# A change to a kernel

A Trainium2 kernel in raw Bass. Each change is traced through the code before it is run; then its result is given, and at the end why.

## The inputs

From the reference program:

~~~python
D_MODEL = 1024
BATCH = 1
SEQ = 2048
DEPTH = 2
DEC_BATCH = 1
DEC_SEQ = 64
PAST_LEN = 2048
CHUNK = 64
N_A_LAYERS = DEPTH // 2
N_B_LAYERS = DEPTH - N_A_LAYERS
D_RNN = D_MODEL
GATE_BLOCK = 256
N_GATE_BLOCKS = D_RNN // GATE_BLOCK
CONV_W = 4
LRU_C = 8.0
HEAD_DIM = 64
N_HEADS = D_MODEL // HEAD_DIM
N_KV = 2
GROUP = N_HEADS // N_KV
WINDOW = 128
WIN_CHUNKS = WINDOW // CHUNK
EPS = 1e-6
NEG = -1e30
kernel_name = "yoco_rglru_swa_sink_stream_step"
_drawn_inputs = setup_inputs
def setup_inputs(seed: int = 0) -> dict:
    key = jax.random.key(seed)
    ks = jax.random.split(key, 32)
    f32 = jnp.float32
    nrm = lambda k, shape, scale: jax.random.normal(k, shape, f32) * scale
    u = jax.random.uniform(ks[14], (N_A_LAYERS, D_RNN), f32, 0.9, 0.999)
    return {
        "x_prompt": nrm(ks[0], (BATCH, SEQ, D_MODEL), 1.0),
        "x_sample": nrm(ks[1], (DEC_BATCH, DEC_SEQ, D_MODEL), 1.0),
        "state_conv": nrm(ks[2], (N_A_LAYERS, DEC_BATCH, CONV_W - 1, D_RNN), 1.0),
        "state_rglru": nrm(ks[3], (N_A_LAYERS, DEC_BATCH, D_RNN), 0.5),
        "cache_k_win": nrm(ks[4], (DEC_BATCH, WINDOW, N_KV, HEAD_DIM), 1.0),
        "cache_v_win": nrm(ks[5], (DEC_BATCH, WINDOW, N_KV, HEAD_DIM), 1.0),
        "norm_a": 1.0 + nrm(ks[6], (N_A_LAYERS, D_MODEL), 0.02),
        "w_in_a": nrm(ks[7], (N_A_LAYERS, D_MODEL, 2 * D_RNN), D_MODEL ** -0.5),
        "conv_w": nrm(ks[8], (N_A_LAYERS, CONV_W, D_RNN), CONV_W ** -0.5),
        "conv_b": nrm(ks[9], (N_A_LAYERS, D_RNN), 0.02),
        "w_gate_x": nrm(ks[10], (N_A_LAYERS, N_GATE_BLOCKS, GATE_BLOCK, GATE_BLOCK), GATE_BLOCK ** -0.5),
        "b_gate_x": nrm(ks[11], (N_A_LAYERS, D_RNN), 0.02),
        "w_gate_a": nrm(ks[12], (N_A_LAYERS, N_GATE_BLOCKS, GATE_BLOCK, GATE_BLOCK), GATE_BLOCK ** -0.5),
        "b_gate_a": nrm(ks[13], (N_A_LAYERS, D_RNN), 0.02),
        "lru_lambda": jnp.log(u) - jnp.log1p(-u),
        "w_out_a": nrm(ks[15], (N_A_LAYERS, D_RNN, D_MODEL), D_RNN ** -0.5),
        "norm_kv": 1.0 + nrm(ks[16], (D_MODEL,), 0.02),
        "w_kv": nrm(ks[17], (D_MODEL, 2 * N_KV * HEAD_DIM), D_MODEL ** -0.5),
        "k_norm": 1.0 + nrm(ks[18], (HEAD_DIM,), 0.02),
        "norm_b": 1.0 + nrm(ks[19], (N_B_LAYERS, D_MODEL), 0.02),
        "w_in_b": nrm(ks[20], (N_B_LAYERS, D_MODEL, 2 * N_HEADS * HEAD_DIM), D_MODEL ** -0.5),
        "q_norm": 1.0 + nrm(ks[21], (N_B_LAYERS, HEAD_DIM), 0.02),
        "sinks": nrm(ks[22], (N_B_LAYERS, N_HEADS), 0.5),
        "w_out_b": nrm(ks[23], (N_B_LAYERS, N_HEADS * HEAD_DIM, D_MODEL), (N_HEADS * HEAD_DIM) ** -0.5),
    }
def setup_inputs(seed=0):
    import zlib
    import numpy as np
    out = dict(_drawn_inputs(seed))
    spreads = {}
    factors = {'b_gate_x': 7.186,
     'b_gate_a': 8.0,
     'norm_kv': 2.853,
     'k_norm': 2.835,
     'norm_b': 8.0,
     'q_norm': 8.0,
     'sinks': 8.0}
    for name, (base, spread) in spreads.items():
        noise = np.random.default_rng([zlib.crc32(name.encode()), seed]).standard_normal(out[name].shape)
        drawn = base * np.exp(spread * noise) if base else spread * noise
        out[name] = __import__('jax').numpy.asarray(drawn.astype(out[name].dtype))
    for name, factor in factors.items():
        out[name] = (out[name] * factor).astype(out[name].dtype)
    return out
~~~

## The kernel

This version passes the check below. Parts that the changes do not touch are left out, as marked.

~~~python
from contextlib import ExitStack
import concourse.bass as bass
from concourse import mybir
from concourse.alu_op_type import AluOpType as ALU
F32 = mybir.dt.float32
F32R = mybir.dt.float32r
ACT = mybir.ActivationFunctionType
AX = mybir.AxisListType
P = 128
D = 1024
NB = D // P
SAMPLE = 64
# ... lines 13 to 15 left out
CHUNK = 64
HEAD = 64
# ... lines 18 to 20 left out
PT = 352
PN = TOTAL // PT
RT = 264
RN = TOTAL // RT
AT = 256
AN = PROMPT // AT
# ... lines 27 to 38 left out
def need(eng, sem, value):
    if isinstance(value, int) and value <= 0:
        return
    eng.wait_ge(sem, value)
# ... lines 43 to 54 left out
def build(nc, A):
    stack = ExitStack()
    with stack:
        def sem(name):
            return stack.enter_context(nc.semaphore(name))
# ... lines 60 to 71 left out
        ident = sb("ident", [P, P])
# ... lines 73 to 85 left out
        banks = [stack.enter_context(nc.psum_tensor(f"bank{i}", [P, 512], F32)) for i in range(4, 8)]
        s_banks = stack.enter_context(nc.psum_tensor("s_banks", [P, 4, 512], F32))
        bank = [s_banks[:, i, :] for i in range(4)] + [b[:, :] for b in banks]
# ... lines 89 to 111 left out
        def project_memory(tag, heads):
            with ExitStack() as own:
# ... lines 114 to 116 left out
                m.banks = [bank[(0 if heads else 4) + i] for i in range(4)]
                m.sum_bank = bank[4 if heads else 0]
# ... lines 119 to 190 left out
        r.m2_done = sem("r_m2_done")
        r.ix_done = sem("r_ix_done")
        r.mult_done = sem("r_mult_done")
        r.bx_done = sem("r_bx_done")
        r.scan_done = sem("r_scan_done")
        r.h_kept = sem("r_h_kept")
        r.y_done = sem("r_y_done")
        r.y_high = sem("r_y_high")
        r.y_low = sem("r_y_low")
        r.out_done = sem("r_out_done")
        r.resid_done = sem("r_resid_done")
        r.x1_high = sem("r_x1_high")
        r.x1_low = sem("r_x1_low")
        r.sq_done = sem("r_sq_done")
        r.sq_added = sem("r_sq_added")
        r.kv_mm = sem("r_kv_mm")
        r.ms_done = sem("r_ms_done")
        r.std_done = sem("r_std_done")
        r.rstd_done = sem("r_rstd_done")
        r.kv_read = sem("r_kv_read")
        r.k2_done = sem("r_k2_done")
        r.kms_done = sem("r_kms_done")
        r.kstd_done = sem("r_kstd_done")
        r.krec_done = sem("r_krec_done")
        r.k_done = sem("r_k_done")
        r.v_stored = sem("r_v_stored")
        r.k_stored = sem("r_k_stored")
        r.x1_free = sem("r_x1_free")
        b1 = project_memory("b1", True)
        b1.first_weights, b1.next_units = False, 8
        b1.source, b1.dst, b1.unit, b1.gain, b1.phase = A["x1"], (A["qn"], A["sgb"]), U_B1, G_B, 2
        mid.close()
        with ExitStack() as own:
            b = tensors(own)
            m = Parts()
            m.y_hi = [b(f"m_y_hi{i}", [P, NB, AT + SAMPLE], F32R) for i in range(2)]
            m.y_lo = [b(f"m_y_lo{i}", [P, NB, AT + SAMPLE], F32R) for i in range(2)]
            m.xres = b("m_xres", [P, 2, AT + SAMPLE])
            m.out = b("m_out", [P, 2, AT + SAMPLE])
            m.pt_a = b("m_pt_a", [P, 512])
            m.nmax = b("m_nmax", [P, 2, 4])
            m.nm = b("m_nm", [P, 2, 4])
            m.sm = b("m_sm", [P, 2, 4])
            m.es = b("m_es", [P, 2, 4])
            m.den = b("m_den", [P, 2, 4])
            m.dsum = b("m_dsum", [P, 2, 4])
            m.rden = b("m_rden", [P, 2, 4])
            used = (4 * NB + 4) * (AT + SAMPLE) + 512 + 7 * 8
            b("m_gap", [P, 2 * SLOTS_B * D - used])
# ... lines 240 to 249 stand in the diff
        m.xres_loaded, m.stored = sems("m_xres_loaded", 2), sems("m_stored", 2)
        m.k_scaled = sem("m_k_scaled")
        m.s_done = sem("m_s_done")
        m.max_done = sem("m_max_done")
        m.nm_done = sem("m_nm_done")
        m.sm_done = sem("m_sm_done")
        m.exp_done = sem("m_exp_done")
        m.es_done = sem("m_es_done")
        m.dsum_done = sem("m_dsum_done")
        m.rden_done = sem("m_rden_done")
        m.p_done = sem("m_p_done")
        m.t_done = sem("m_t_done")
        m.pta_done = sem("m_pta_done")
        m.ptb_done = sem("m_ptb_done")
        m.pv_done = sem("m_pv_done")
        m.y_done = sem("m_y_done")
        m.y_high = sem("m_y_high")
        m.y_low = sem("m_y_low")
        m.vt_done = sem("m_vt_done")
        m.va_done = sem("m_va_done")
        m.vb_done = sem("m_vb_done")
        m.out_done = sem("m_out_done")
        m.added = sem("m_added")
        m.p_zero = sem("m_p_zero")
        m.v_zero = sem("m_v_zero")
        three = ((0, 0), (0, 1), (1, 0))
        def nothing(s, j):
            pass
        def load_input(eng, m, s, blk):
            nx = m.x.shape[1]
            need(eng, m.x_lo, NB * s + blk + 1 - nx)
            need(eng, m.sq_done, NB * s + blk + 1 - nx)
            eng.dma_start(m.x[:, blk % nx, :], m.source.rearrange("(b p) t -> p b t", p=P)[:, blk, cols(s * PT, PT)])\
               .then_inc(m.x_loaded[blk % nx], 16)
        def high_input(eng, m, s, par, blk):
            nx, n = m.x.shape[1], NB * s + blk
            eng.wait_ge(m.x_loaded[blk % nx], 16 * ((NB // nx) * s + blk // nx + 1))
            if blk == 0:
                need(eng, m.proj_done, 2 * NB * (s - 1))
            nc.scalar.activation(m.hi[par][:, blk, :], m.x[:, blk % nx, :], ACT.Copy,
                                 scale=vec[:, m.gain, blk:blk + 1]).then_inc(m.x_hi, 1)
            need(eng, m.sq_added, n)
            nc.scalar.activation(m.sq[:, 0, :], m.x[:, blk % nx, :], ACT.Square).then_inc(m.sq_done, 1)
        def low_input(eng, m, s, par, blk):
            nx, n = m.x.shape[1], NB * s + blk
            eng.wait_ge(m.x_hi, n + 1)
            nc.vector.scalar_tensor_tensor(out=m.lo[par][:, blk, :], in0=m.x[:, blk % nx, :],
                                           scalar=vec[:, m.gain, blk:blk + 1], in1=m.hi[par][:, blk, :].bitcast(F32),
                                           op0=ALU.mult, op1=ALU.subtract).then_inc(m.x_lo, 1)
            eng.wait_ge(m.sq_done, n + 1)
            if blk == 0:
                need(eng, m.ms_done, s)
                nc.vector.tensor_copy(m.acc[:, 0, :], m.sq[:, 0, :]).then_inc(m.sq_added, 1)
            else:
                eng.wait_ge(m.sq_added, n)
                nc.vector.tensor_tensor(m.acc[:, 0, :], m.acc[:, 0, :], m.sq[:, 0, :], ALU.add)\
                  .then_inc(m.sq_added, 1)
        def run_project(eng, m, body):
            if m.first_weights:
                body(0, 0)
            body(1, 1)
            with eng.Fori(0, (PN - 2) // 2) as i:
                body(i * 2 + 2, 0)
                body(i * 2 + 3, 1)
            body(PN, PN % 2)
        def project_sync(eng, m, starts):
            def body(s, par):
                for j in range(2 * NB):
                    if isinstance(s, int) and s == PN and j in starts:
                        starts[j]()
                    if known(s, 0, PN - 1) and j < NB:
                        load_input(eng, m, s, j)
                    if known(s, 1, PN):
                        t = s - 1
                        if j >= NB:
                            eng.wait_ge(m.silu_done, NB * t + j - NB + 1)
                        elif m.heads:
                            eng.wait_ge(m.q_normed, NB * t + j + 1)
# ... lines 328 to 336 left out
        def project_scalar(eng, m, after):
            def body(s, par):
# ... lines 339 to 344 left out
                for j in range(2 * NB):
# ... lines 346 to 356 left out
                    if known(s, 1, PN):
                        if m.heads and 2 <= j < NB + 2:
# ... lines 359 to 361 left out
                            nc.scalar.activation(m.qstd[:, :], bank[5 + q % 2][:, 0:PT], ACT.Sqrt,
                                                 scale=1.0 / HEAD, bias=eps[:, 0:1]).then_inc(m.qstd_done, 1)
# ... lines 364 to 374 left out
        def decays(eng):
# ... lines 376 to 384 left out
            step(nc.vector.tensor_tensor(z, e, tmp, ALU.mult))
            step(nc.vector.tensor_tensor(z2, z, z, ALU.mult))
            step(nc.vector.memset(acc, 1.0 / (2 * LW_TERMS + 1)))
            for k in range(LW_TERMS - 1, -1, -1):
                step(nc.vector.tensor_tensor(acc, acc, z2, ALU.mult))
                step(nc.vector.tensor_scalar(acc, acc, 1.0 / (2 * k + 1), None, ALU.add))
            step(nc.vector.tensor_tensor(acc, acc, z, ALU.mult))
            step(nc.vector.tensor_scalar(tmp, vec[:, LAM, :], -1.0, 0.0, ALU.mult, ALU.max))
            step(nc.vector.scalar_tensor_tensor(out=tmp, in0=acc, scalar=2.0, in1=tmp, op0=ALU.mult, op1=ALU.add))
            nc.vector.tensor_scalar(neg_decay[:, :], tmp, -4.0, None, ALU.mult)
            nc.vector.tensor_scalar(decay[:, :], tmp, 4.0, None, ALU.mult).then_inc(lw_step, 1)
        def project_vector(eng, m, after):
            def norm_head(t, q):
# ... lines 398 to 401 left out
                nc.vector.tensor_tensor(m.out[:, place(q), :], m.q[:, q % 4, :], m.qstd[:, :], ALU.mult)\
# ... lines 403 to 413 left out
            def body(s, par):
# ... lines 415 to 418 left out
                for j in range(2 * NB):
                    if known(s, 1, PN):
# ... lines 421 to 435 left out
                        nc.vector.tensor_tensor(dst, m.banks[j % 4][:, 0:PT], m.std[:, :], ALU.mult)\
# ... lines 437 to 440 left out
            def branch(s, t, j):
# ... lines 442 to 445 left out
                for w0, o, width in parts:
                    op = nc.vector.tensor_tensor(m.xb[:, q, w0 + HALO:w0 + HALO + width], m.banks[j % 4][:, o:o + width],
                                                 m.std[:, o:o + width], ALU.mult)
# ... lines 449 to 459 left out
                for tap in range(CONV):
                    if tap:
                        eng.wait_ge(m.conv_step, base + len(parts) * tap)
                    for w0, o, width in parts:
                        x = m.xb[:, q, w0 + tap:w0 + tap + width]
                        out = m.out[:, place(j), o:o + width]
                        if tap == 0:
                            op = nc.vector.tensor_scalar(out, x, vec[:, CW, j:j + 1], vec[:, CB, j:j + 1],
                                                         ALU.mult, ALU.add)
                        else:
                            op = nc.vector.scalar_tensor_tensor(out=out, in0=x, scalar=vec[:, CW + tap, j:j + 1],
                                                                in1=out, op0=ALU.mult, op1=ALU.add)
# ... lines 472 to 481 left out
        def project_tensor(eng, m, after):
            def head_sum(t, q):
                eng.wait_ge(m.q2_done, NB * t + q + 1)
                need(eng, m.qstd_done, NB * t + q - 1)
                nc.tensor.matmul(bank[5 + q % 2][:, 0:PT], head_ones[:, :], m.q2[:, q % 2, :], start=True, stop=True)\
                  .then_inc(m.qms_done, 1)
            def body(s, par):
# ... lines 489 to 491 left out
                for j in range(2 * NB):
# ... lines 493 to 495 left out
                    for n, (kt, (pw, px)) in enumerate((kt, q) for kt in range(NB) for q in three):
# ... lines 497 to 499 left out
                        mm = nc.tensor.matmul(m.banks[j % 4][:, 0:PT], w[pw][:, kt * P:(kt + 1) * P], x[:, kt, :],
                                              start=(n == 0), stop=(n == 3 * NB - 1))
                    mm.then_inc(m.proj_done, 1)
# ... lines 503 to 524 left out
        def high_part(eng, u, freed=None, count=0):
# ... lines 526 to 586 left out
        def run_recurrent(eng, turn, last, after=None):
# ... lines 588 to 598 left out
        def queries_inputs(s, g):
            at = {(RN, 2): (0,), (RN, 3): (1, 2), (RN + 1, 0): (3, 4), (RN + 1, 1): (5, 6, 7)}
            return at.get((s, g), ()) if isinstance(s, int) else ()
# ... lines 602 to 688 left out
        def recurrent_vector(eng):
# ... lines 690 to 694 left out
            def one_minus(s, par, g):
                n, q = NG * s + g, g % 2
                eng.wait_ge(r.a2_done, n + 1)
                nc.vector.scalar_tensor_tensor(out=r.th[:, q, :, :], in0=r.tr[:, q, :, :], scalar=1.0,
                                               in1=r.th[:, q, :, :], op0=ALU.add, op1=ALU.mult).then_inc(r.m2_done, 1)
            def gated_input(s, par, g):
                n, q = NG * s + g, g % 2
                eng.wait_ge(r.gates_read, 4 * n + 4)
                nc.vector.scalar_tensor_tensor(out=r.ti[:, q, :, :], in0=r.ti[:, q, :, :], scalar=1.0,
                                               in1=r.xc[:, g, :, :], op0=ALU.add, op1=ALU.mult).then_inc(r.ix_done, 1)
            def scan(s, par, g):
# ... lines 706 to 709 left out
                for blk in range(2):
                    c = 2 * g + blk
                    if first:
                        nc.vector.tensor_tensor_scan(r.th[:, q, blk, 0:SAMPLE], r.a[:, q, blk, 0:SAMPLE],
                                                     r.ti[:, q, blk, 0:SAMPLE], vec[:, H0, c:c + 1],
                                                     ALU.mult, ALU.add)
                        i = nc.vector.tensor_tensor_scan(r.th[:, q, blk, SAMPLE:RT], r.a[:, q, blk, SAMPLE:RT],
                                                         r.ti[:, q, blk, SAMPLE:RT], 0.0, ALU.mult, ALU.add)
                    else:
                        i = nc.vector.tensor_tensor_scan(r.th[:, q, blk, :], r.a[:, q, blk, :], r.ti[:, q, blk, :],
                                                         h_last[:, c:c + 1], ALU.mult, ALU.add)
# ... lines 721 to 730 left out
            def residual(pair, q):
# ... lines 732 to 735 left out
                nc.vector.tensor_tensor(r.x1[:, q, :], bank[4 + q][:, 0:RT], r.x1[:, q, :], ALU.add)\
# ... lines 737 to 739 left out
                nc.vector.tensor_scalar(r.x1_hi[:, q, :], r.x1[:, q, :], vec[:, G_KV, blk:blk + 1], None, ALU.mult)\
                  .then_inc(r.x1_high, 1)
                need(eng, r.sq_added, mth - 1)
                nc.vector.tensor_tensor(r.sq[:, q, :], r.x1[:, q, :], r.x1[:, q, :], ALU.mult).then_inc(r.sq_done, 1)
                eng.wait_ge(r.x1_high, mth + 1)
                nc.vector.scalar_tensor_tensor(out=r.x1_lo[:, q, :], in0=r.x1[:, q, :],
                                               scalar=vec[:, G_KV, blk:blk + 1], in1=r.x1_hi[:, q, :].bitcast(F32),
                                               op0=ALU.mult, op1=ALU.subtract).then_inc(r.x1_low, 1)
# ... lines 748 to 757 left out
            def tail_read(t):
# ... lines 759 to 764 left out
                nc.vector.tensor_tensor(r.k[:, :], bank[6][:, 0:RT], r.rstd[:, :], ALU.mult).then_inc(r.kv_read, 1)
                need(eng, r.v_stored, 16 * t)
                nc.vector.tensor_tensor(r.v[:, :], bank[7][:, 0:RT], r.rstd[:, :], ALU.mult).then_inc(r.kv_read, 1)
                eng.wait_ge(r.kv_read, 2 * t + 1)
                need(eng, r.kms_done, t)
                nc.vector.tensor_tensor(r.k2[:, :], r.k[:, :], r.k[:, :], ALU.mult).then_inc(r.k2_done, 1)
            def tail_norm(t):
# ... lines 772 to 774 left out
                nc.vector.scalar_tensor_tensor(out=r.k[:, :], in0=r.k[:, :], scalar=vec[:, KN, 0:1], in1=r.std[:, :],
                                               op0=ALU.mult, op1=ALU.mult).then_inc(r.k_done, 1)
# ... lines 777 to 811 left out
        def recurrent_scalar(eng):
# ... lines 813 to 816 left out
            def gates(s, g):
                n, q = NG * s + g, g % 2
                need(eng, r.scan_done, 2 * (n - 1))
                for mat, dst in enumerate((r.ti, r.tr)):
                    for blk in range(2):
                        c = 2 * g + blk
                        eng.wait_ge(r.gates_done, 4 * n + 2 * mat + blk + 1)
                        nc.scalar.activation(dst[:, q, blk, :], bank[2 * mat + blk][:, 0:RT], ACT.Tanh, scale=0.5,
# ... lines 825 to 837 left out
            def turn(s, par, g):
# ... lines 839 to 843 left out
                if known(s, 2, RN + 1) and g == 2:
                    eng.wait_ge(r.ms_done, t + 1)
                    need(eng, r.k_done, t)
                    nc.scalar.activation(r.std[:, :], bank[5][:, 0:RT], ACT.Sqrt, scale=1.0 / D,
                                         bias=eps[:, 0:1]).then_inc(r.std_done, 1)
                if known(s, 2, RN + 1) and g == 3:
                    eng.wait_ge(r.rstd_done, t + 1)
                    eng.wait_ge(r.kms_done, t + 1)
                    nc.scalar.activation(r.std[:, :], bank[5][:, 0:RT], ACT.Sqrt, scale=1.0 / HEAD,
# ... lines 853 to 865 left out
        def recurrent_gpsimd(eng):
# ... lines 867 to 872 left out
            def output(s, par, g):
# ... lines 874 to 876 left out
                nc.gpsimd.tensor_tensor(r.th[:, q, :, :], r.th[:, q, :, :], r.sg[:, q, :, :], ALU.mult)\
# ... lines 878 to 882 left out
            def scan_input(s, par, g):
# ... lines 884 to 886 left out
                nc.gpsimd.tensor_tensor(r.ti[:, q, :, :], r.ti[:, q, :, :], r.th[:, q, :, :], ALU.mult)\
# ... lines 888 to 907 left out
        def recurrent_tensor(eng):
            def gates(s, g):
# ... lines 910 to 913 left out
                for mat in range(2):
                    for ob in range(2):
                        need(eng, r.gates_read, 4 * (n - 1) + 2 * mat + ob + 1)
                        for i, (kt, (pw, px)) in enumerate((kt, c) for kt in range(2) for c in three):
                            at = (mat * 2 + kt) * 2 * P + ob * P
                            mm = nc.tensor.matmul(bank[2 * mat + ob][:, 0:RT], w[pw][:, at:at + P],
                                                  x[px][:, q, kt, :], start=(i == 0), stop=(i == 5))
                        mm.then_inc(r.gates_done, 1)
            def kv(t, blk):
# ... lines 923 to 927 left out
                for o in range(2):
                    w = slot(UNITS_GATE + o)
                    for i, (pw, px) in enumerate(three):
                        mm = nc.tensor.matmul(bank[6 + o][:, 0:RT], w[pw][:, blk * P:(blk + 1) * P],
                                              (r.x1_hi, r.x1_lo)[px][:, blk % 2, :],
                                              start=(blk == 0 and i == 0), stop=(blk == NB - 1 and i == 2))
                mm.then_inc(r.kv_mm, 1)
            def out(t, tp, blk):
# ... lines 936 to 945 left out
                for i, (kt, (pw, px)) in enumerate((kt, c) for kt in range(NB) for c in three):
                    mm = nc.tensor.matmul(bank[4 + blk % 2][:, 0:RT], w[pw][:, kt * P:(kt + 1) * P],
                                          (r.y_hi, r.y_lo)[px][tp][:, kt, :], start=(i == 0), stop=(i == 3 * NB - 1))
                mm.then_inc(r.out_done, 1)
            def token_sum(t):
                eng.wait_ge(r.sq_added, NB * (t + 1))
                eng.wait_ge(r.resid_done, NB * (t + 1))
                nc.tensor.matmul(bank[5][:, 0:RT], ones[:, :], r.acc[:, :], start=True, stop=True)\
                  .then_inc(r.ms_done, 1)
            def key_sum(t, last):
# ... lines 956 to 958 left out
                nc.tensor.matmul(bank[5][:, 0:RT], head_ones[:, :], r.k2[:, :], start=True, stop=True)\
# ... lines 960 to 993 left out
        k_src = A["k"].rearrange("(n d) t -> d n t", d=HEAD)
        k0_src = A["k0"].rearrange("(n d) t -> d n t", d=HEAD)
# ... lines 996 to 1007 left out
        def out_bank(ts, blk):
            return bank[6] if isinstance(ts, int) and ts == AN and blk % 2 else bank[7]
# ... lines 1010 to 1013 left out
        def attention_sync(eng):
            def tile(s, par, parts=range(4)):
                done = m.tile_loaded[par]
                if isinstance(s, int) and s == 0:
                    eng.dma_start(m.q[0][:, 0, :, :], q_src[:, :, 0:SAMPLE]).then_inc(done, 16)
                    for e in range(2):
                        half = m.k[0][e * HEAD:(e + 1) * HEAD, :, :]
                        eng.dma_start(half[:, :, 0:WINDOW], k0_src).then_inc(done, 16)
                        eng.dma_start(half[:, :, WINDOW:WINDOW + SAMPLE], k_src[:, :, 0:SAMPLE]).then_inc(done, 16)
                    eng.dma_start(m.vt[0][:, 0:WINDOW], A["v0"]).then_inc(done, 16)
                    eng.dma_start(m.vt[0][:, WINDOW:WINDOW + SAMPLE], A["v"][:, 0:SAMPLE]).then_inc(done, 16)
                    return
                at = (s - 1) * AT + SAMPLE
# ... lines 1027 to 1029 left out
                w0, width = (WINDOW, AT) if first else (0, WINDOW + AT)
                for part in parts:
                    if part == 0:
                        for e in range(2):
                            eng.dma_start(m.k[par][e * HEAD:(e + 1) * HEAD, :, w0:w0 + width],
                                          k_src[:, :, cols(at - WINDOW + w0, width)]).then_inc(done, 16)
                    if part == 1:
                        eng.dma_start(m.vt[par][:, w0:w0 + width], A["v"][:, cols(at - WINDOW + w0, width)])\
                           .then_inc(done, 16)
                    for j in ((), (0,), (1, 2), (3,))[part]:
                        eng.dma_start(m.q[par][:, j, :, :], q_src[:, :, cols(at + j * CHUNK, CHUNK)])\
                           .then_inc(done, 16)
            def tile_gate(s, par):
                if isinstance(s, int) and s == 0:
                    eng.dma_start(m.sg[0][:, :, 0:SAMPLE], sgb_src[:, :, 0:SAMPLE]).then_inc(m.sg_loaded[0], 16)
                else:
                    eng.dma_start(m.sg[par][:, :, :], sgb_src[:, :, cols((s - 1) * AT + SAMPLE, AT)])\
# ... lines 1047 to 1064 left out
            def load_residual(ts, blk):
                nth = NB * (ts - 1) + blk
                need(eng, m.added, nth - 1)
                eng.dma_start(m.xres[:, blk % 2, 0:AT], x1_dst[:, blk, cols((ts - 1) * AT + SAMPLE, AT)])\
                   .then_inc(m.xres_loaded[blk % 2], 16)
            project_sync(eng, b1, {0: start})
            eng.wait_ge(b1.proj_done, 2 * NB * PN)
            tile_gate(0, 0)
            tile_gate(1, 1)
            run_attention(eng, body)
            load_residual(AN - 1, 6)
            load_residual(AN - 1, 7)
            for blk in range(NB):
                need(eng, m.added, NB * (AN - 1) + blk - 1)
                eng.dma_start(m.xres[:, blk % 2, 0:AT], x1_dst[:, blk, TOTAL - AT:TOTAL])\
                   .then_inc(m.xres_loaded[blk % 2], 16)
                eng.dma_start(m.xres[:, blk % 2, AT:AT + SAMPLE], x1_dst[:, blk, 0:SAMPLE])\
                   .then_inc(m.xres_loaded[blk % 2], 16)
            for q in range(2):
                eng.wait_ge(m.stored[q], 16 * (4 * (AN - 1) + 8))
            eng.wait_ge(misc_stored, 160)
        def run_attention(eng, body):
            for s in range(4):
                body(s, s % 2)
            with eng.Fori(0, (AN - 4) // 2) as i:
                body(i * 2 + 4, 0)
                body(i * 2 + 5, 1)
            body(AN, 0)
        def loaded(eng, s, par):
            eng.wait_ge(m.tile_loaded[par], s * 56 + (112 if par == 0 else 56))
        def valid(s, i):
            return WINDOW - CHUNK * (i // 2) if isinstance(s, int) and s == 1 and i < 4 else 0
        def attention_tensor(eng):
            def scores(s, par, i):
                u, (j, n) = unit_of(s, i), divmod(i, 2)
                if i == 0:
                    eng.wait_ge(m.k_scaled, s + 1)
                need(eng, m.exp_done, 4 * (u - 1))
                v0 = valid(s, i)
                for e in range(2):
                    rows = slice(e * HEAD, (e + 1) * HEAD)
                    for bp in range(2):
                        blk = 4 * n + 2 * bp
                        mm = nc.tensor.matmul(s_banks[:, 2 * (i % 2) + e, bp * 192 + v0:(bp + 1) * 192],
                                              m.q[par][rows, j, blk:blk + 2, :].rearrange("p b t -> p (b t)"),
                                              m.k[par][rows, n, j * CHUNK + v0:j * CHUNK + 192],
                                              start=True, stop=True, skip_group_check=True)
                mm.then_inc(m.s_done, 1)
            def transpose_p(s, par, i):
                u = unit_of(s, i)
                eng.wait_ge(m.p_done, u + 1)
                need(eng, m.pta_done, u)
                need(eng, m.ptb_done, u)
                if i == 0:
                    eng.wait_ge(m.va_done, s + 1)
# ... lines 1120 to 1127 stand in the diff
                need(eng, m.pta_done, before)
                need(eng, m.ptb_done, before)
# ... lines 1130 to 1141 stand in the diff
                eng.wait_ge(m.ptb_done, u + 1)
                eng.wait_ge(m.va_done, s + 1)
# ... lines 1144 to 1155 stand in the diff
                last = isinstance(ts, int) and ts == AN
                eng.wait_ge(w_split, U_OUT_B + blk + 1)
                eng.wait_ge(m.y_low, 2 + 8 * ts)
                need(eng, m.added, nth - 1 if last and blk else nth)
                w = slot_of(U_OUT_B + blk)
                for n, (kt, (pw, px)) in enumerate((kt, c) for kt in range(NB) for c in three):
                    mm = nc.tensor.matmul(out_bank(ts, blk)[:, 0:width], w[pw][:, kt * P:(kt + 1) * P],
                                          (m.y_hi, m.y_lo)[px][tp][:, kt, 0:width], start=(n == 0),
                                          stop=(n == 3 * NB - 1))
                mm.then_inc(m.out_done, 1)
            def body(s, par):
                for i in range(units(s)):
                    one, two, ob = lagged_unit(s, par, i, 1), lagged_unit(s, par, i, 2), out_block(s, i)
                    scores(s, par, i)
                    if two:
                        values(*two)
                    if one:
                        transpose_p(*one)
                    if ob:
                        output(ob[0], par if i < 2 else 1 - par, ob[1], AT)
                    if i == 0:
                        transpose_v(s, par)
            eng.wait_ge(b1.evacuated, 2 * NB * PN)
            run_attention(eng, body)
            s, par = LAST, LAST % 2
            for i in range(2):
                values(*lagged_unit(s, par, i, 2))
                if i == 0:
                    transpose_p(*lagged_unit(s, par, i, 1))
                output(s - 2, par, NB - 2 + i, AT)
            for blk in range(NB):
                output(s - 1, 1 - par, blk, AT + SAMPLE)
        def attention_vector(eng):
            def scale_keys(s, par):
                loaded(eng, s, par)
                w0, w1 = (0, WINDOW + SAMPLE) if isinstance(s, int) and s == 0 else (0, WINDOW + AT)
                if isinstance(s, int) and s == 1:
                    w0 = WINDOW
                nc.vector.tensor_scalar(m.k[par][:, :, w0:w1], m.k[par][:, :, w0:w1], kq_scale[:, 0:1], None,
                                        ALU.mult).then_inc(m.k_scaled, 1)
            def maximum(s, par, i):
                u, q, n = unit_of(s, i), i % 2, i % 2
                v0 = valid(s, i)
                if v0 and i < 2:
                    eng.wait_ge(m.t_done, u - 1)
                    nc.vector.memset(m.p[:, q, :, 0:WINDOW], 0.0).then_inc(m.p_zero, 1)
                eng.wait_ge(m.s_done, u + 1)
                pair = s_banks[:, 2 * q:2 * q + 2, 0:384].rearrange("p e (b k) -> p e b k", b=2)
                nc.vector.tensor_reduce(m.nmax[:, q, :].rearrange("p (e b) -> p e b", e=2), pair[:, :, :, v0:192],
                                        AX.X, ALU.max, negate=True).then_inc(m.max_done, 1)
                eng.wait_ge(m.max_done, u + 1)
                need(eng, m.exp_done, 4 * (u - 1))
                nc.vector.tensor_tensor(m.nm[:, q, :], m.nmax[:, q, :], neg_sink[:, 4 * n:4 * n + 4], ALU.min)\
                  .then_inc(m.nm_done, 1)
                eng.wait_ge(m.nm_done, u + 1)
                need(eng, m.es_done, u - 1)
                nc.vector.tensor_tensor(m.sm[:, q, :], m.nm[:, q, :], sink[:, 4 * n:4 * n + 4], ALU.add)\
                  .then_inc(m.sm_done, 1)
            def normalise(s, par, i):
                u, q = unit_of(s, i), i % 2
                eng.wait_ge(m.exp_done, 4 * u + 4)
                eng.wait_ge(m.es_done, u + 1)
                nc.vector.tensor_tensor(m.dsum[:, q, :], m.den[:, q, :], m.es[:, q, :], ALU.add).then_inc(m.dsum_done, 1)
# ... lines 1219 to 1236 stand in the diff
                need(eng, m.y_low, u - 1)
                eng.wait_ge(m.sg_loaded[par], s * 8 + (16 if par == 0 else 8))
                c0 = j * CHUNK
                nc.vector.tensor_tensor(m.y[:, q, :, :], bank[6][:, 0:AT].rearrange("p (b t) -> p b t", b=4),
                                        m.sg[par][:, 4 * n:4 * n + 4, c0:c0 + CHUNK], ALU.mult).then_inc(m.y_done, 1)
                eng.wait_ge(m.y_done, u + 1)
                dst = y_part(m.y_hi, s, par, i)
                nc.vector.tensor_copy(dst, m.y[:, q, :, :]).then_inc(m.y_high, 1)
            def add(ts, blk, width):
                nth, q = NB * (ts - 1) + blk, blk % 2
                eng.wait_ge(m.out_done, nth + 1)
                eng.wait_ge(m.xres_loaded[q], residual_count(ts, blk))
                each = 2 if isinstance(ts, int) and ts == AN else 1
                need(eng, m.stored[q], 16 * (4 * (ts - 1) + each * (blk // 2)))
                nc.vector.tensor_tensor(m.out[:, q, 0:width], out_bank(ts, blk)[:, 0:width], m.xres[:, q, 0:width], ALU.add)\
                  .then_inc(m.added, 1)
            def body(s, par):
                for i in range(units(s)):
                    one, two, ob = lagged_unit(s, par, i, 1), lagged_unit(s, par, i, 2), out_block(s, i)
                    if one:
                        normalise(*one)
                    maximum(s, par, i)
                    if two:
                        gate(*two)
                    if one:
                        read_pt_b(one[0], one[2])
                    if ob:
                        add(ob[0], ob[1], AT)
                    if i == 0:
                        read_v(s, par)
                    if i == units(s) - 2 and known(s, 0, AN - 1):
                        scale_keys(s + 1, 1 - par)
            def after_project(s, j):
                if isinstance(s, int) and (s, j) == (PN, 12):
                    loaded(eng, 1, 1)
                    nc.vector.memset(m.vt[1][:, 0:WINDOW], 0.0).then_inc(m.v_zero, 1)
                    scale_keys(0, 0)
            project_vector(eng, b1, after_project)
            run_attention(eng, body)
            s, par = LAST, LAST % 2
            one = lagged_unit(s, par, 0, 1)
            normalise(*one)
            gate(*lagged_unit(s, par, 0, 2))
            read_pt_b(one[0], one[2])
            add(s - 2, NB - 2, AT)
            gate(*one)
            add(s - 2, NB - 1, AT)
            for blk in range(NB):
                add(s - 1, blk, AT + SAMPLE)
        def y_part(parts, s, par, i):
            j, n = divmod(i, 2)
            if isinstance(s, int) and s == 0:
                return parts[AN % 2][:, 4 * n:4 * n + 4, AT:AT + SAMPLE]
            return parts[par][:, 4 * n:4 * n + 4, j * CHUNK:(j + 1) * CHUNK]
        def residual_count(ts, blk):
            if isinstance(ts, int) and ts == AN:
                return 16 * (4 * (AN - 1) + 2 * (blk // 2 + 1))
            return 16 * (4 * (ts - 1) + blk // 2 + 1)
        def attention_scalar(eng):
            def store(ts, blk, width):
                nth = NB * (ts - 1) + blk
                eng.wait_ge(m.added, nth + 1)
                eng.dma_start(y_dst[:, blk, cols((ts - 1) * AT + SAMPLE, AT)], m.out[:, blk % 2, 0:AT])\
                   .then_inc(m.stored[blk % 2], 16)
                if width > AT:
                    eng.dma_start(y_dst[:, blk, 0:SAMPLE], m.out[:, blk % 2, AT:width]).then_inc(m.stored[blk % 2], 16)
            def exps(s, i):
                u, q = unit_of(s, i), i % 2
                v0 = valid(s, i)
                eng.wait_ge(m.nm_done, u + 1)
                need(eng, m.t_done, u - 1)
                if v0 and i < 2:
                    eng.wait_ge(m.p_zero, i + 1)
                for e in range(2):
                    for bp in range(2):
                        k = 2 * e + bp
                        nc.scalar.activation(m.p[:, q, k, v0:192],
                                             s_banks[:, 2 * q + e, bp * 192 + v0:(bp + 1) * 192], ACT.Exp,
                                             bias=m.nm[:, q, k:k + 1], accum_out=m.den[:, q, k:k + 1])\
                          .then_inc(m.exp_done, 1)
                eng.wait_ge(m.sm_done, u + 1)
                nc.scalar.activation(m.es[:, q, :], m.sm[:, q, :], ACT.Exp).then_inc(m.es_done, 1)
            def read_pt_a(s, i):
                u = unit_of(s, i)
                eng.wait_ge(m.t_done, u + 1)
# ... lines 1322 to 1328 stand in the diff
            def body(s, par):
                for i in range(units(s)):
                    one = lagged_unit(s, par, i, 1)
                    exps(s, i)
                    if one:
                        read_pt_a(one[0], one[2])
                    ob = out_block(s, i)
                    if ob:
                        store(ob[0], ob[1], AT)
                    if i == 0:
                        read_v(s, par)
            run_attention(eng, body)
            s, par = LAST, LAST % 2
            one = lagged_unit(s, par, 0, 1)
            read_pt_a(one[0], one[2])
            store(s - 2, NB - 2, AT)
            store(s - 2, NB - 1, AT)
            for blk in range(NB):
                store(s - 1, blk, AT + SAMPLE)
        def attention_gpsimd(eng):
            def low(s, par, i):
                u, q = unit_of(s, i), i % 2
                eng.wait_ge(m.y_high, u + 1)
                nc.gpsimd.tensor_tensor(y_part(m.y_lo, s, par, i), m.y[:, q, :, :],
                                        y_part(m.y_hi, s, par, i).bitcast(F32), ALU.subtract).then_inc(m.y_low, 1)
            run_attention(eng, lambda s, par: [low(s, par, i) for i in range(units(s))])
        block = stack.enter_context(nc.Block())
        @block.sync
        def _(eng):
            nc.disable_value_cache = True
            eng.dma_start(vec[:, :, :], A["vec"]).then_inc(const_loaded, 16)
            eng.dma_start(sink[:, :], A["sinks"]).then_inc(const_loaded, 16)
            eng.dma_start(halo[:, :, :], conv0).then_inc(const_loaded, 16)
            recurrent_sync(eng)
            eng.dma_start(A["k_prompt"], A["k"][:, TOTAL - WINDOW:TOTAL]).then_inc(misc_stored, 16)
            eng.dma_start(A["v_prompt"], A["v"][:, TOTAL - WINDOW:TOTAL]).then_inc(misc_stored, 16)
            eng.dma_start(A["k_sample"][:, 0:WINDOW - SAMPLE], A["k0"][:, SAMPLE:WINDOW]).then_inc(misc_stored, 16)
            eng.dma_start(A["k_sample"][:, WINDOW - SAMPLE:WINDOW], A["k"][:, 0:SAMPLE]).then_inc(misc_stored, 16)
            eng.dma_start(A["v_sample"][:, 0:WINDOW - SAMPLE], A["v0"][:, SAMPLE:WINDOW]).then_inc(misc_stored, 16)
            eng.dma_start(A["v_sample"][:, WINDOW - SAMPLE:WINDOW], A["v"][:, 0:SAMPLE]).then_inc(misc_stored, 16)
            attention_sync(eng)
            nc.disable_value_cache = False
        @block.gpsimd
        def _(eng):
            load_unit(eng, 0)
            load_unit(eng, 1)
            nc.gpsimd.memset(ident[:, :], 0.0).then_inc(const_pool, 1)
            eng.wait_ge(const_pool, 1)
            nc.gpsimd.affine_select(out=ident[:, :], in_=ident[:, :], compare_op=ALU.not_equal, fill=1.0, base=0,
# ... lines 1378 to 1382 left out
        def _(eng):
# ... lines 1384 to 1392 left out
        def _(eng):
# ... lines 1394 to 1397 left out
            for e in range(2):
                nc.vector.memset(head_ones[e * HEAD:(e + 1) * HEAD, e * HEAD:(e + 1) * HEAD], 1.0)\
                  .then_inc(const_made, 1)
            eng.wait_ge(const_loaded, 16 * N_CONST)
            nc.vector.tensor_scalar(neg_sink[:, :], sink[:, :], -1.0, None, ALU.mult).then_inc(const_made, 1)
            nc.vector.tensor_scalar(kq_scale[:, :], vec[:, QN, 0:1], HEAD ** -0.5, None, ALU.mult)\
              .then_inc(const_made, 1)
            nc.vector.tensor_scalar(half_bias[:, :, :], vec[:, B_X:B_A + 1, :], 0.5, None, ALU.mult)\
# ... lines 1406 to 1409 left out
        def _(eng):
# ... lines 1411 to 1421 left out
def layout(inputs):
# ... lines 1423 to 1440 left out
    return {
# ... lines 1442 to 1447 left out
        "sinks": np.ascontiguousarray(np.repeat(sinks, HEAD, 0)),
# ... lines 1449 to 1455 left out
def kernel(**inputs):
# ... lines 1457 to 1465 left out
    def rows(a):
# ... lines 1467 to 1469 left out
    def window(a):
        return np.ascontiguousarray(a.T).reshape(1, WINDOW, 2, HEAD)
    return (y[None, SAMPLE:], y[None, :SAMPLE], rows(o["conv_prompt"]), state(o["h_prompt"]),
            window(o["k_prompt"]), window(o["v_prompt"]), rows(o["conv_sample"]), state(o["h_sample"]),
            window(o["k_sample"]), window(o["v_sample"]))
~~~

## The check

Each version is built for the chip and then run in the instruction-level simulator with its race detector on. The run must end, and the outputs must be finite and agree with the reference within bounds. A version can fail by a data race, a semaphore race, a deadlock, NaN or inf, wrong values, a read of memory that it has not written, or a refusal by the build. The simulator fills memory that was never written with NaN and refuses most reads of bytes that still belong to an earlier tile. The race detector takes semaphore waits and drains, with what follows from them, as order. Queue order serves between TensorE's matmuls and transposes, except in the row-tile case below; on another engine it does not order a compute instruction's write after an earlier compute instruction's read, whatever the distance. It also counts as data races, when nothing orders them, two engines on one PSUM bank and 32-partition quadrant, reads included; two matmuls from different row tiles of one tiling mode into one bank and quadrant; and two Pool instructions in which different Q7 cores both read or both write the same 16 partitions, the cores being counted from each operand's start partition. A wait on an engine's compute instruction covers its earlier compute instructions. Most reads of SBUF or PSUM bytes last written under another tensor's name are refused, padding included.

## Change 1, to the kernel above

~~~diff
--- before.py
+++ after.py
@@ -240,10 +240,11 @@
             m.q = [b(f"m_q{i}", [P, AT // CHUNK, NB, CHUNK]) for i in range(2)]
             m.k = [b(f"m_k{i}", [P, 2, WINDOW + AT]) for i in range(2)]
             m.vt = [b(f"m_vt{i}", [P, WINDOW + AT]) for i in range(2)]
-            m.v = [b(f"m_v{i}", [P, 5, P]) for i in range(2)]
+            m.v = [b(f"m_v{i}", [P, 6, P]) for i in range(2)]
             m.p = b("m_p", [P, 2, 4, 192])
+            m.p_own = b("m_p_own", [P, 2, 4, CHUNK])
             m.sg = [b(f"m_sg{i}", [P, NB, AT]) for i in range(2)]
-            m.pt_b = b("m_pt_b", [P, 512])
+            m.pt_b = b("m_pt_b", [P, 256])
             m.y = b("m_y", [P, 2, 4, CHUNK])
         m.sg_loaded = sems("m_sg_loaded", 2)
         m.tile_loaded = sems("m_tile_loaded", 2)
@@ -1120,8 +1121,10 @@
                     eng.wait_ge(m.vb_done, s + 1)
                 for k in range(4):
                     nc.tensor.transpose(bank[4][:, k * P:(k + 1) * P], m.p[:, i % 2, k, 0:P], ident[:, :])
-                for k in range(4):
-                    mm = nc.tensor.transpose(bank[5][:, k * P:(k + 1) * P], m.p[:, i % 2, k, CHUNK:192], ident[:, :])
+                for e in range(2):
+                    mm = nc.tensor.transpose(bank[5][:, e * P:(e + 1) * P],
+                                             m.p_own[:, i % 2, 2 * e:2 * e + 2, :].rearrange("p b k -> p (b k)"),
+                                             ident[:, :])
                 mm.then_inc(m.t_done, 1)
             def transpose_v(s, par):
                 before = unit_of(s, 0)
@@ -1130,12 +1133,13 @@
                 loaded(eng, s, par)
                 if isinstance(s, int) and s == 1:
                     eng.wait_ge(m.v_zero, 1)
-                pairs = 2 if isinstance(s, int) and s == 0 else 5
-                for k in range(min(pairs, 4)):
+                full = 2 if isinstance(s, int) and s == 0 else 5
+                for k in range(min(full, 4)):
                     nc.tensor.transpose(bank[4][:, k * P:(k + 1) * P], m.vt[par][:, k * CHUNK:k * CHUNK + P], ident[:, :])
-                k = pairs - 1
-                nc.tensor.transpose(bank[5][:, 0:P], m.vt[par][:, k * CHUNK:k * CHUNK + P], ident[:, :])\
-                  .then_inc(m.vt_done, 1)
+                if full == 5:
+                    nc.tensor.transpose(bank[5][:, 0:P], m.vt[par][:, 4 * CHUNK:4 * CHUNK + P], ident[:, :])
+                nc.tensor.transpose(bank[5][0:CHUNK, P:2 * P], m.vt[par][:, full * CHUNK:(full + 1) * CHUNK],
+                                    ident[:, :]).then_inc(m.vt_done, 1)
             def values(s, par, i):
                 u, (j, n) = unit_of(s, i), divmod(i, 2)
                 eng.wait_ge(m.pta_done, u + 1)
@@ -1144,12 +1148,15 @@
                 eng.wait_ge(m.vb_done, s + 1)
                 need(eng, m.y_done, u)
                 for e in range(2):
-                    out = bank[6][e * HEAD:(e + 1) * HEAD, 0:AT]
-                    nc.tensor.matmul(out, m.v[par][:, j, n * HEAD:(n + 1) * HEAD], m.pt_a[:, e * AT:(e + 1) * AT],
-                                     start=True, stop=False, skip_group_check=True)
-                    mm = nc.tensor.matmul(out, m.v[par][HEAD:P, j + 1, n * HEAD:(n + 1) * HEAD],
-                                          m.pt_b[HEAD:P, e * AT:(e + 1) * AT], start=False, stop=True,
-                                          skip_group_check=True)
+                    for bp in range(2):
+                        out = bank[6][e * HEAD:(e + 1) * HEAD, bp * P:(bp + 1) * P]
+                        rows = slice(bp * CHUNK, (bp + 1) * CHUNK)
+                        at = e * AT + bp * P
+                        nc.tensor.matmul(out, m.v[par][:, j, n * HEAD:(n + 1) * HEAD], m.pt_a[:, at:at + P],
+                                         start=True, stop=False, skip_group_check=True)
+                        mm = nc.tensor.matmul(out, m.v[par][rows, j + 2 - bp, n * HEAD:(n + 1) * HEAD],
+                                              m.pt_b[rows, e * P:(e + 1) * P], start=False, stop=True,
+                                              skip_group_check=True)
                 mm.then_inc(m.pv_done, 1)
             def output(ts, tp, blk, width):
                 nth = NB * (ts - 1) + blk
@@ -1219,18 +1226,24 @@
                 eng.wait_ge(m.dsum_done, u + 1)
                 nc.vector.reciprocal(m.rden[:, q, :], m.dsum[:, q, :]).then_inc(m.rden_done, 1)
                 eng.wait_ge(m.rden_done, u + 1)
+                need(eng, m.t_done, u - 1)
                 for k in range(4):
-                    op = nc.vector.tensor_scalar(m.p[:, q, k, :], m.p[:, q, k, :], m.rden[:, q, k:k + 1], None, ALU.mult)
+                    nc.vector.tensor_scalar(m.p_own[:, q, k, :], m.p[:, q, k, P:192], m.rden[:, q, k:k + 1], None,
+                                            ALU.mult)
+                    op = nc.vector.tensor_scalar(m.p[:, q, k, 0:P], m.p[:, q, k, 0:P], m.rden[:, q, k:k + 1], None,
+                                                 ALU.mult)
                 op.then_inc(m.p_done, 1)
             def read_pt_b(s, i):
                 u = unit_of(s, i)
                 eng.wait_ge(m.t_done, u + 1)
                 need(eng, m.pv_done, u)
-                nc.vector.tensor_copy(m.pt_b[HEAD:P, :], bank[5][HEAD:P, :]).then_inc(m.ptb_done, 1)
+                nc.vector.tensor_copy(m.pt_b[:, :], bank[5][:, 0:256]).then_inc(m.ptb_done, 1)
             def read_v(s, par):
-                pairs = 2 if isinstance(s, int) and s == 0 else 5
+                full = 2 if isinstance(s, int) and s == 0 else 5
                 eng.wait_ge(m.vt_done, s + 1)
-                nc.vector.tensor_copy(m.v[par][:, pairs - 1, :], bank[5][:, 0:P]).then_inc(m.vb_done, 1)
+                if full == 5:
+                    nc.vector.tensor_copy(m.v[par][:, 4, :], bank[5][:, 0:P])
+                nc.vector.tensor_copy(m.v[par][0:CHUNK, full, :], bank[5][0:CHUNK, P:2 * P]).then_inc(m.vb_done, 1)
             def gate(s, par, i):
                 u, (j, n), q = unit_of(s, i), divmod(i, 2), i % 2
                 eng.wait_ge(m.pv_done, u + 1)
@@ -1322,7 +1335,7 @@
                 need(eng, m.pv_done, u)
                 nc.scalar.activation(m.pt_a[:, :], bank[4][:, :], ACT.Copy).then_inc(m.pta_done, 1)
             def read_v(s, par):
-                n = 1 if isinstance(s, int) and s == 0 else 4
+                n = 2 if isinstance(s, int) and s == 0 else 4
                 eng.wait_ge(m.vt_done, s + 1)
                 nc.scalar.activation(m.v[par][:, 0:n, :], bank[4][:, 0:n * P].rearrange("p (a b) -> p a b", a=n),
                                      ACT.Copy).then_inc(m.va_done, 1)
~~~

### Trace

1. Hunks in order.
 - Allocation: `m.v` goes from 5 to 6 slots, `m.p_own` [P,2,4,64] is new, and `m.pt_b` shrinks from 512 to 256 columns.
 - `transpose_p`: bank 5 takes two 128x128 transposes of `m.p_own` in place of four overlapping ones of `m.p`.
 - `transpose_v`: `full` replaces `pairs`, and a 64-column transpose goes to `bank[5][0:CHUNK, P:2 * P]`.
 - `values`: bank 6 is written per `bp`, in halves of 128 columns, and the second matmul uses rows 0:64 or 64:128.
 - `normalise`: a new `t_done` wait, and the result is split over `p_own` and `p[0:128]`.
 - `read_pt_b`: all 128 partitions, 256 columns. Vector `read_v`: up to two copies. Scalar `read_v`: n is 2 for s=0.

2. Space. Per partition, `m.v` grows 2 x 128 floats, `p_own` adds 512 and `pt_b` drops 256, so growth is 512 floats, or 2 KiB. The enclosing total (lines 60-85, 114-116 and `SLOTS_B`) is left out and cannot be formed. `m.q`, `m.k` and `m.vt`, which are filled during the last projection pass, come before the growth and keep their offsets. `m.sg` moves up 256+512 floats. What the earlier projection held at those bytes is left out. `tile_gate` follows `eng.wait_ge(b1.proj_done, 2 * NB * PN)`, but what lies under `sg` cannot be settled from the printed lines.

3. Is the index algebra of `p_own` right? Scores put keys 0:192 of head pair k=2e+bp in `p[:, q, k, :]`. `normalise` sends keys 128:192 to `p_own[:, q, k, :]`. The transpose for e reads blocks 2e and 2e+1 as 128 contiguous columns, so its output partition is bp*64+key and its column is e*128+query. `values` reads `m.pt_b[rows, e * P:(e + 1) * P]` with rows bp*64 onward, which matches. `pt_a` columns are e*256+bp*128, the same as k*128.

4. Do the V rows match? Slot j holds vt columns 64j to 64j+127, so own keys are chunk j+2. For bp=0, rows 0:64 of slot j+2 hold chunk j+2; for bp=1, rows 64:128 of slot j+1 hold chunk j+2. `j + 2 - bp` is therefore correct. At j=3, bp=0 this needs slot 5 rows 0:64, written from vt columns 320:384 (`full`=5). At s=0, j=0 it needs slots 0 and 1 (scalar, n=2, bank 4 columns 0:256) and slot 2 rows 0:64, from vt 128:192, all loaded for the sample tile. Slot 5 rows 64:128 are never written, and no j reaches them, since the greatest j+1 is 4. All bytes read have a writer under the name `m.v`.

5. Operand legality. The 64-column transpose has K=128, M=64 and output [64,128] at partition 0, and `ident` is 128x128, so the shapes agree. The half-row matmuls have both operands starting at partition 0 or at 64, and outputs at 0 or 64. These are legal tile positions. One matmul writes 128 fp32 columns inside one bank.

6. Does accumulation survive? For e=0 the order is: full matmul with `start=True` on columns 0:128, row half 0 with `start=False`, full matmul with `start=True` on 128:256, row half 64 with `start=False`. The Trainium skill's PSUM page says that a first matmul clears the bits of the whole bank over the quadrants it writes, not the data. The second start thus clears bits of columns 0:128, but that group is already complete. Nothing accumulates there again before the next unit starts it anew. For e=1 the quadrants are 2 and 3. The values hold.

7. Do row tiles now collide in bank 6? For e=0, R0 (rows 0:64, columns 0:128) and R64 (rows 64:128, columns 128:256) write the same bank and quadrants 0 and 1, with one tile size. The PSUM page makes different row tiles of one mode in one bank and quadrant an error if simultaneous. Between the two stands F, `m.v[par][:, j, ...]` with all 128 rows, into the same quadrants. F is not in the half-row mode; it occupies both row halves. By the stated check, queue order serves for R0 before F, and for F before R64, since neither pair is two row tiles of one mode. Order then follows transitively. Across e, R64 of e=0 and R0 of e=1 are in different quadrants. Between units, `need(eng, m.y_done, u)` stands before the first F. The access is ordered if the detector takes order through F; this remains the least certain point.

8. `scores` also uses both row halves, but each e writes its own bank `2 * (i % 2) + e`, so it does not pair with bank 6.

9. Is `p_own` overwritten while still being read? `normalise` for unit u writes slot q, last read by the transpose of unit u-2. `need(eng, m.t_done, u - 1)` covers units 0 to u-2. For u=0 and 1 no wait is needed; at u=2 the wait is 1, which is unit 0. Can that wait hang? Before `normalise` of u, the vector queue already ran `read_pt_b` of u-1, which waited for `t_done` u. The wait is met on arrival.

10. Vector reads `p[:, q, k, P:192]`; the next writer there is `exps` of u+2, which waits for `t_done` u+1, hence the transpose of u, hence `p_done` u+1. That increment is on the last `tensor_scalar` and covers the earlier ones. The `memset` of 0:128 has `t_done` u-1. For s=1, v0=128, `exps` writes 128:192 and the memset supplies the zeros; for v0=64 the range 0:64 keeps scaled zeros. All is written before being read.

11. Bank 5. `transpose_v` waits for `pta_done` and `ptb_done` at `before`, so all earlier readers of banks 4 and 5 are done. Its increment is on the last transpose, always issued. Vector's two copies carry one increment on the second, which covers the first; `transpose_p` at i=0 waits for `vb_done` s+1 before refilling. Here bank 4 is read by scalar alone and bank 5 by vector alone, so no two reading engines share a bank.

12. `m.pt_b` is rewritten after `need(eng, m.pv_done, u)`, so values of units up to u-1 are complete. `m.v[par]` at tile s was last read by values of tile s-2, issued in tile s-1 at i=1, before `transpose_v` of s in the TensorE queue. The wait on `vt_done` covers them.

13. Weighing. Indices, coverage of new bytes, bits and semaphore counts all close. The riskiest new access is R0 with R64 in bank 6, closed by the full-row matmul `m.v[par][:, j, n * HEAD:(n + 1) * HEAD], m.pt_a[:, at:at + P]` between them. Residual doubt lies in a detector that pairs them regardless, and in the unseen memory overlay. The forecast is a pass, with a data race as the likeliest failure.

Verdict before the run: it passes the check (chance of passing: 66 in 100).

### Result

The version failed with a data race.

~~~text
PsumBankConflict: PSUM bank conflict (core 0): PE WRITE(bank6) and the earlier PE WRITE(bank6) both use PSUM bank 2, partitions 0-31, and nothing orders them: the earlier instruction is PE instruction #7395 and engine PE is only synchronized with PE instructions through #7389. PSUM collision: two Tensor Engine matmuls from different row tiles (stationary operands at SBUF partitions 0 and 64, tiling mode 64x64) write the same PSUM bank quadrant (partitions 0-63 and 0-63) without ordering. The PE array runs different row tiles of one tiling mode concurrently; on trn2 this is NRT error 1004 (PSUM_COLLISION) at 4 or more fp32 columns per matmul and silently wrong sums at 1-2 columns.
Prior Instruction I-19552 :  PE Matmult out=[dt.float32@bank6_set:[[512, 64], [1, 128]]] in=[dt.float32@m_pt_b_set:[[256, 64], [1, 128]], dt.float32@m_v0_set+256:[[768, 64], [1, 64]]] start_tensor_calc=False stop_tensor_calc=True tile_size=(64, 64) tile_position=(0, 0) 
Current Instruction I-19554 :  PE Matmult out=[dt.float32@bank6_set+128:[[512, 64], [1, 128]]] in=[dt.float32@m_pt_b_set+16384:[[256, 64], [1, 128]], dt.float32@m_v0_set+49280:[[768, 64], [1, 64]]] start_tensor_calc=False stop_tensor_calc=True tile_size=(64, 64) tile_position=(64, 0) 
~~~

## Trying a fix

The message pairs two row halves of `values` at e = 0. I-19552 (bp = 0) reads rows 0:64 at tile (0, 0) and writes bank 6 columns 0:128. I-19554 (bp = 1) reads rows 64:128 at tile (64, 0) and writes columns 128:256. Both write partitions 0-63. Step 7 let the full-row matmul between them order the pair, but PE is synchronized only through #7389. The change caused this by making the row half follow `bp`, while the output quadrants follow `e`; the old code read rows 64:128 throughout. At e = 1 the same slip stands in partitions 64-127. A repair can keep one row tile per quadrant. A semaphore between the halves would do, but packing `p_own` so that the row half follows `e` needs no new wait.

~~~diff
--- before.py
+++ after.py
@@ -1149,13 +1149,11 @@
                 need(eng, m.y_done, u)
                 for e in range(2):
-                    for bp in range(2):
-                        out = bank[6][e * HEAD:(e + 1) * HEAD, bp * P:(bp + 1) * P]
-                        rows = slice(bp * CHUNK, (bp + 1) * CHUNK)
-                        at = e * AT + bp * P
-                        nc.tensor.matmul(out, m.v[par][:, j, n * HEAD:(n + 1) * HEAD], m.pt_a[:, at:at + P],
-                                         start=True, stop=False, skip_group_check=True)
-                        mm = nc.tensor.matmul(out, m.v[par][rows, j + 2 - bp, n * HEAD:(n + 1) * HEAD],
-                                              m.pt_b[rows, e * P:(e + 1) * P], start=False, stop=True,
-                                              skip_group_check=True)
+                    out = bank[6][e * HEAD:(e + 1) * HEAD, 0:AT]
+                    rows = slice(e * CHUNK, (e + 1) * CHUNK)
+                    nc.tensor.matmul(out, m.v[par][:, j, n * HEAD:(n + 1) * HEAD], m.pt_a[:, e * AT:(e + 1) * AT],
+                                     start=True, stop=False, skip_group_check=True)
+                    mm = nc.tensor.matmul(out, m.v[par][rows, j + 2 - e, n * HEAD:(n + 1) * HEAD],
+                                          m.pt_b[rows, 0:AT], start=False, stop=True,
+                                          skip_group_check=True)
                 mm.then_inc(m.pv_done, 1)
             def output(ts, tp, blk, width):
@@ -1229,6 +1227,6 @@
                 need(eng, m.t_done, u - 1)
                 for k in range(4):
-                    nc.vector.tensor_scalar(m.p_own[:, q, k, :], m.p[:, q, k, P:192], m.rden[:, q, k:k + 1], None,
-                                            ALU.mult)
+                    nc.vector.tensor_scalar(m.p_own[:, q, 2 * (k % 2) + k // 2, :], m.p[:, q, k, P:192],
+                                            m.rden[:, q, k:k + 1], None, ALU.mult)
                     op = nc.vector.tensor_scalar(m.p[:, q, k, 0:P], m.p[:, q, k, 0:P], m.rden[:, q, k:k + 1], None,
                                                  ALU.mult)
~~~

`p_own` slot 2 * bp + e puts key rows of e at e * 64 and queries of bp at column bp * 128. Tile row 0 then writes only partitions 0-63 and tile row 64 only 64-127, so the pair is gone. `j + 2 - e` picks the same V chunk, and no semaphore count or space total changes. A wrong permutation would give wrong values, but the indices close. The unseen overlay under `m.sg` may still hide a second fault. Chance of passing: 85 in 100.

The patched version passed the check.

The pass confirms that the patched `values` brings no unordered row-tile pair and that the new packing of `p_own` agrees with `j + 2 - e`; the patched version was not run on a chip. The patch cures the fault: the half-row tiles now write different quadrants, and no wait is added. It gives up only the change's split of `values` by `bp`. One row tile per quadrant is one way to repair the fault, not a condition that every repair must meet: two row tiles may write one quadrant where a semaphore wait or a drain orders them. No other printed place needs mending.

## Why change 1 failed

The deciding rule stands in the check: queue order serves between TensorE's matmuls and transposes, except for two matmuls from different row tiles of one tiling mode into one bank and quadrant. It goes by bank and quadrant, so disjoint columns do not help. Before the change, the short matmul in `values` always used `HEAD:P`, a single row tile.

The PSUM page of the Trainium skill makes such writes an error when they are simultaneous. Whether they can overlap on a chip with a full-row matmul between them is unclear (not run).

The trace in hindsight. Step 7 went wrong. It found the exact pair, then closed it with "Order then follows transitively", assuming that two queue-order edges through the full-row matmul F add up to order between R0 and R64. The message shows that they do not in this check, and no wait is printed inside the `for bp in range(2)` loop. Step 13 leaned on F again, while admitting the doubt.

Step 5 called the tile positions legal, which is true but does not bear on order. Steps 3 and 4 hold for the failing version. The patched version changes the packing they describe, with `e` and `bp` trading places in `pt_b`, and keeps each product on the same keys. The growth of 512 floats and the `t_done` counts recount correctly and are untouched by the patch.

To carry over. When a change makes matmuls from different row tiles of one tiling mode write one PSUM bank and quadrant, look for a semaphore wait or a drain that orders them, directly or through what follows from it. A full-row matmul queued between them is not taken as order by this check, nor are disjoint columns.
